# A change to a kernel

A Trainium2 kernel in Tile. Each change is traced through the code before it is run; then its result is given, and at the end why.

## The inputs

From the reference program:

~~~python
D_MODEL = 1024
BATCH = 1
SEQ = 2048
DEPTH = 1
HEAD_DIM = 64
N_HEADS = D_MODEL // HEAD_DIM
N_SB_HEADS = N_HEADS // 2
N_CA_HEADS = N_HEADS - N_SB_HEADS
D_SB = N_SB_HEADS * HEAD_DIM
D_CA = N_CA_HEADS * HEAD_DIM
D_IN = 3 * D_SB + 3 * D_CA
D_FF = 4 * D_MODEL
CHUNK = 64
LEFT_CHUNKS = 8
BAND = (LEFT_CHUNKS + 1) * CHUNK
REL_CLIP = 128
N_REL = 2 * REL_CLIP + 1
Q_BLOCK = 128
EPS = 1e-6
NEG_INF = -1e30
kernel_name = "hybrid_stickbreak_chunkrel_adaln_encoder"
_drawn_inputs = setup_inputs
def setup_inputs(seed: int = 0) -> dict:
    key = jax.random.key(seed)
    ks = jax.random.split(key, 16)
    f32 = jnp.float32
    x = jax.random.normal(ks[0], (BATCH, SEQ, D_MODEL), f32)
    c = jax.random.normal(ks[1], (BATCH, D_MODEL), f32)
    g_norm1 = 1.0 + 0.01 * jax.random.normal(ks[2], (DEPTH, D_MODEL), f32)
    w_in = jax.random.normal(ks[3], (DEPTH, D_MODEL, D_IN), f32) * D_MODEL ** -0.5
    g_q = 1.0 + 0.01 * jax.random.normal(ks[4], (DEPTH, HEAD_DIM), f32)
    g_k = 1.0 + 0.01 * jax.random.normal(ks[5], (DEPTH, HEAD_DIM), f32)
    rel_bias = 0.1 * jax.random.normal(ks[6], (DEPTH, N_CA_HEADS, N_REL), f32)
    w_o = jax.random.normal(ks[7], (DEPTH, D_MODEL, D_MODEL), f32) * D_MODEL ** -0.5
    g_norm2 = 1.0 + 0.01 * jax.random.normal(ks[8], (DEPTH, D_MODEL), f32)
    w1 = jax.random.normal(ks[9], (DEPTH, D_MODEL, D_FF), f32) * D_MODEL ** -0.5
    w2 = jax.random.normal(ks[10], (DEPTH, D_FF, D_MODEL), f32) * D_FF ** -0.5
    w_ada = jax.random.normal(ks[11], (DEPTH, D_MODEL, 6 * D_MODEL), f32) * (0.5 * D_MODEL ** -0.5)
    b_ada = 0.01 * jax.random.normal(ks[12], (DEPTH, 6 * D_MODEL), f32)
    return {"x": x, "c": c, "g_norm1": g_norm1, "w_in": w_in, "g_q": g_q, "g_k": g_k,
            "rel_bias": rel_bias, "w_o": w_o, "g_norm2": g_norm2, "w1": w1, "w2": w2,
            "w_ada": w_ada, "b_ada": b_ada}
def setup_inputs(seed=0):
    import zlib
    import numpy as np
    out = dict(_drawn_inputs(seed))
    spreads = {}
    factors = {'g_norm1': 8.0, 'g_q': 8.0, 'g_k': 8.0, 'rel_bias': 8.0, 'g_norm2': 8.0, 'b_ada': 3.443}
    for name, (base, spread) in spreads.items():
        noise = np.random.default_rng([zlib.crc32(name.encode()), seed]).standard_normal(out[name].shape)
        drawn = base * np.exp(spread * noise) if base else spread * noise
        out[name] = __import__('jax').numpy.asarray(drawn.astype(out[name].dtype))
    for name, factor in factors.items():
        out[name] = (out[name] * factor).astype(out[name].dtype)
    return out
~~~

## The kernel

This version passes the check below. Parts that the changes do not touch are left out, as marked.

~~~python
from contextlib import ExitStack
from itertools import product
import concourse.bass as bass
import concourse.tile as tile
from concourse import mybir
from concourse.masks import make_identity
from concourse._compat import with_exitstack
F32 = mybir.dt.float32
F32R = mybir.dt.float32r
BF16 = mybir.dt.bfloat16
AF = mybir.ActivationFunctionType
ALU = mybir.AluOpType
AX = mybir.AxisListType
PSUM = bass.MemoryType.PSUM
DRAM = bass.MemoryType.DRAM
P = 128
S = 2048
D = 1024
HD = 64
NH = 8
DFF = 4096
KT = D // P
TB = 512
NTB = S // TB
CW = 256
NEG = -1e30
EPS = 1e-6
class Ordered:
    def __init__(self, tc, eng):
        self.tc, self.eng = tc, eng
    def __getattr__(self, name):
        f = getattr(self.eng, name)
        return lambda *x, **y: self.tc.keep_in_program_order(f(*x, **y))
class Later:
    def __init__(self):
        self.jobs = []
    def add(self, ticks, job):
        self.jobs.append([ticks, job])
    def tick(self):
        for j in self.jobs:
            j[0] -= 1
        now = [j for j in self.jobs if j[0] <= 0]
        self.jobs = [j for j in self.jobs if j[0] > 0]
        for j in now:
            j[1]()
    def flush(self):
        while self.jobs:
            self.jobs.pop(0)[1]()
@with_exitstack
def encoder_kernel(ctx, tc, xT, c, g1, g2, w_in, gqk, bias, w_o, w1, w2, w_ada, b_ada, out):
    nc = tc.nc
    act, dve, pool, sp = nc.scalar, nc.vector, nc.gpsimd, nc.sync
    pe = Ordered(tc, nc.tensor)
    osp = Ordered(tc, nc.sync)
    WIN = 640
    cpool = ctx.enter_context(tc.tile_pool(name="cpool", bufs=1))
    dram = ctx.enter_context(tc.tile_pool(name="dram", bufs=1, space=DRAM))
    hx = ctx.enter_context(ExitStack())
    hxp = hx.enter_context(tc.tile_pool(name="hxp", bufs=1))
    def scratch(name, shape, *counts):
        return {i: dram.tile(shape, F32, name=name + "_".join(map(str, i))) for i in product(*map(range, counts))}
    scr_q = scratch("scr_q", [P, 2, TB], 2, NTB, NH // 2)
    scr_k = scratch("scr_k", [2, P, TB], 2, NTB, NH // 2)
    scr_v = scratch("scr_v", [TB, NH // 2, 2 * HD], 2, NTB, 2)
    scr_m = scratch("scr_m", [P, TB], NTB, KT)
    scr_x = scratch("scr_x", [P, TB], NTB, KT)
    scr_w = scratch("scr_w", [P, KT, 2, CW], 12)
    scr_wo = scratch("scr_wo", [P, 2, KT, P], KT)
    scr_b = scratch("scr_b", [P, WIN], NH)
    scr_h = dram.tile([P, KT, 2, TB], F32, name="scr_h")
    ident = cpool.tile([P, P], F32, name="ident")
    make_identity(nc, ident)
    identb = cpool.tile([P, P], BF16, name="identb")
    dve.tensor_copy(identb, ident)
    maskb = cpool.tile([P, P], BF16, name="maskb")
    pool.memset(maskb, 0.0)
    pool.affine_select(
        out=maskb, in_=maskb, pattern=[[1, P]], base=0, channel_multiplier=-1,
        compare_op=ALU.is_gt, fill=NEG,
    )
    ones = cpool.tile([P, P], F32, name="ones")
    pool.memset(ones, 1.0)
    zero = cpool.tile([P, 1], F32, name="zero")
    pool.memset(zero, 0.0)
    mhalf = cpool.tile([P, 2 * NH], F32, name="mhalf")
    pool.memset(mhalf, -0.5)
    gcol = cpool.tile([P, 2, KT], F32, name="gcol")
    gqk_sb = cpool.tile([P, 2], F32, name="gqk_sb")
    gqk_s = cpool.tile([P, 2], F32, name="gqk_s")
    bcol = cpool.tile([P, 6 * KT], F32, name="bcol")
    mod = cpool.tile([P, 6 * KT], F32, name="mod")
    aff = cpool.tile([P, 2, KT], F32, name="aff")
    later = Later()
    def split(hi, lo, src, lo_eng=None):
        act.copy(hi, src)
        (lo_eng or dve).tensor_tensor(lo, src, hi.bitcast(F32), op=ALU.subtract)
    def rsqrt(y, v, t):
        n = v.shape[-1]
        pool.tensor_tensor(y, v, mhalf[:, :n], op=ALU.pow)
        dve.tensor_tensor(t, y, y, op=ALU.mult)
        dve.tensor_tensor(t, t, v, op=ALU.mult)
        dve.tensor_scalar(t, t, -0.5, 1.5, op0=ALU.mult, op1=ALU.add)
        dve.tensor_tensor(y, y, t, op=ALU.mult)
    def norm_sums(pl, src, tg, eng=None):
        acc = pl.tile([P, TB], F32, tag="nsa", name=f"nsa{tg}")
        for k in range(KT):
            x = src(k)
            if k == 0:
                act.activation(acc, x, AF.Square)
                continue
            sq = pl.tile([P, TB], F32, tag="nsq", name=f"nsq{tg}_{k}")
            act.activation(sq, x, AF.Square)
            (eng or dve).tensor_tensor(acc, acc, sq, op=ALU.add)
        return acc
    def norm_rstd(pl, pp, acc, tg):
        pv = pp.tile([P, TB], F32, tag="ps", name=f"pv{tg}")
        for i in range(4):
            pe.matmul(pv[:, i : i + 1], acc[:, i * P : (i + 1) * P], ones[:, 0:1], start=True, stop=True)
        v = pl.tile([P, 4], F32, tag="nv", name=f"nv{tg}")
        dve.tensor_scalar(v, pv[:, 0:4], 1.0 / D, EPS, op0=ALU.mult, op1=ALU.add)
        y = pl.tile([P, 4], F32, tag="ny", name=f"ny{tg}")
        t = pl.tile([P, 4], F32, tag="nt", name=f"nt{tg}")
        rsqrt(y, v, t)
        dg = pl.tile([P, 4, P], F32, tag="ndg", name=f"ndg{tg}", bufs=1)
        for i in range(4):
            dve.tensor_scalar_mul(dg[:, i, :], ident, y[:, i : i + 1])
        return dg
    def norm_spread(pl, pp, dg, tg):
        pr = pp.tile([P, TB], F32, tag="ps", name=f"pr{tg}")
        for i in range(4):
            pe.matmul(pr[:, i * P : (i + 1) * P], ones, dg[:, i, :], start=True, stop=True)
        r = pl.tile([P, TB], F32, tag="nsa", name=f"nr{tg}")
        dve.tensor_copy(r, pr)
        return r
    def norm_apply(which, x, k, dst, pl, tg):
        j = 3 * which * KT + k
        a, b = aff[:, which, k : k + 1], mod[:, j : j + 1]
        hi, lo = dst[:, k, 0, :], dst[:, k, 1, :]
        act.activation(hi, x, AF.Identity, scale=a, bias=b)
        y = pl.tile([P, TB], F32, tag="nsq", name=f"nap{tg}_{k}")
        dve.tensor_scalar(y, x, a, b, op0=ALU.mult, op1=ALU.add)
        dve.tensor_tensor(lo, y, hi.bitcast(F32), op=ALU.subtract)
    def mm3(ps, st_hi, st_lo, mv_hi, mv_lo, first, last):
        pe.matmul(ps, st_hi, mv_hi, start=first, stop=False)
        pe.matmul(ps, st_hi, mv_lo, start=False, stop=False)
        pe.matmul(ps, st_lo, mv_hi, start=False, stop=last)
    def store_qk(kind, ca, ps, pl, pair, tb, nm, g=None):
        st = pl.tile([P, 2, TB], F32R, tag="st", name=f"st{nm}")
        if g is None:
            split(st[:, 0, :], st[:, 1, :], ps)
        else:
            act.activation(st[:, 0, :], ps, AF.Copy, scale=g)
            dve.scalar_tensor_tensor(st[:, 1, :], ps, g, st[:, 0, :].bitcast(F32), op0=ALU.mult, op1=ALU.subtract)
        at = (ca, tb, pair)
        sp.dma_start(scr_k[at].rearrange("l d t -> d l t") if kind else scr_q[at], st.bitcast(F32))
    def store_v(ca, ps, pl, hf, tb, t2, nm):
        sv = pl.tile([P, 2, 4, 2, HD], F32R, tag="st", name=f"sv{nm}")
        split(sv[:, :, :, 0, :], sv[:, :, :, 1, :], ps.rearrange("p (t h d) -> p t h d", t=2, d=HD))
        sp.dma_start(
            scr_v[ca, tb, hf][t2 * 2 * P : (t2 + 1) * 2 * P].rearrange("(t p) h e -> p t (h e)", p=P),
            sv.rearrange("p t h l d -> p t (h l d)").bitcast(F32),
        )
    def residual(g, n, ps, xr):
        dve.scalar_tensor_tensor(xr, ps, mod[:, 2 * KT + n : 2 * KT + n + 1], xr, op0=ALU.mult, op1=ALU.add)
        sp.dma_start(scr_x[g, n], xr)
    def load_residual(g, n, pl):
        xr = pl.tile([P, TB], F32, tag="xr", name=f"xr{g}_{n}")
        sp.dma_start(xr, xT[n * P : (n + 1) * P, g * TB : (g + 1) * TB])
        return xr
    SBQK, CAQK, VALS = (2, 3, 0, 1), (6, 7, 8, 9), (4, 5, 10, 11)
    with ExitStack() as ph:
        adap = ph.enter_context(tc.tile_pool(name="adap", bufs=1))
        adaw = ph.enter_context(tc.tile_pool(name="adaw", bufs=4))
        xp = ph.enter_context(tc.tile_pool(name="xp", bufs=KT + 2))
        hp = ph.enter_context(tc.tile_pool(name="hp", bufs=1))
        np_ = ph.enter_context(tc.tile_pool(name="np_", bufs=2))
        wp = ph.enter_context(tc.tile_pool(name="wp", bufs=2))
        stp = ph.enter_context(tc.tile_pool(name="stp", bufs=4))
        pp = ph.enter_context(tc.tile_pool(name="ppA", bufs=8, space=PSUM))
        cb = adap.tile([P, D], F32, name="cb")
        cs = adap.tile([P, D], F32, name="cs")
        def ada_column(j, wa):
            m = mod[:, j : j + 1]
            dve.tensor_tensor_reduce(cb, wa, cs, 1.0, bcol[:, j : j + 1], ALU.mult, ALU.add, m)
        behind = Later()
        def ada(j, q=sp):
            wa = adaw.tile([P, D], F32, tag="wa", name=f"wa{j}")
            q.dma_start(wa, w_ada[j * P : (j + 1) * P, :])
            behind.add(2, lambda: ada_column(j, wa))
        def affine(which):
            sc = mod[:, (3 * which + 1) * KT : (3 * which + 2) * KT]
            dve.scalar_tensor_tensor(aff[:, which, :], sc, 1.0, gcol[:, which, :], op0=ALU.add, op1=ALU.mult)
        def load_raw(half, piece, q=sp):
            wr = wp.tile([P, KT, CW], F32, tag="wr", name=f"wr{half}_{piece}")
            q.dma_start(wr, w_in[piece])
            return wr
        def load_w(half, piece, q=sp, wr=None):
            if wr is None:
                wr = load_raw(half, piece, q)
            wh = wp.tile([P, KT, CW], F32R, tag="wh", name=f"wh{half}_{piece}")
            wl = wp.tile([P, KT, CW], F32R, tag="wl", name=f"wl{half}_{piece}")
            for k in (slice(0, KT // 2), slice(KT // 2, KT)):
                split(wh[:, k], wl[:, k], wr[:, k], pool)
            if q is sp:
                keep_w(half, piece, wh, wl)
            return wh, wl
        def keep_w(half, piece, wh, wl):
            if half == 0 and piece not in CAQK:
                for l, w in enumerate((wh, wl)):
                    sp.dma_start(scr_w[piece,][:, :, l, :], w.bitcast(F32))
        def project(piece, tb, ht, wh, wl):
# ... lines 212 to 214 left out
            if not ca and kind < 2:
                for n in range(2):
                    ps = pp.tile([P, TB], F32, tag="ps", name=f"pq{nm}_{n}")
                    cl = slice(n * P, (n + 1) * P)
                    for k in range(KT):
                        mm3(ps, wh[:, k, cl], wl[:, k, cl], ht[:, k, 0, :], ht[:, k, 1, :], k == 0, k == KT - 1)
                    store_qk(kind, 0, ps, stp, hf * 2 + n, tb, f"{nm}_{n}")
                    yield
                return
            if kind < 2:
                qh = stp.tile([P, 4, CW], F32, tag="qh", name=f"qh{nm}", bufs=2)
            for t2 in range(2):
                ps = pp.tile([P, TB], F32, tag="ps", name=f"pt{nm}_{t2}")
                for tt in range(2):
                    tl = slice((2 * t2 + tt) * P, (2 * t2 + tt + 1) * P)
                    for k in range(KT):
                        mm3(
                            ps[:, tt * CW : (tt + 1) * CW], ht[:, k, 0, tl], ht[:, k, 1, tl],
                            wh[:, k, :], wl[:, k, :], k == 0, k == KT - 1,
                        )
                if kind == 2:
# ... lines 236 to 238 left out
                sq = np_.tile([P, TB], F32, tag="nsq", name=f"csq{nm}_{t2}")
                act.activation(sq, ps, AF.Square)
                v = np_.tile([P, NH], F32, tag="cv", name=f"cv{nm}_{t2}")
                dve.tensor_reduce(v, sq.rearrange("p (h d) -> p h d", d=HD), axis=AX.X, op=ALU.add)
                dve.tensor_scalar(v, v, 1.0 / HD, EPS, op0=ALU.mult, op1=ALU.add)
                y = np_.tile([P, NH], F32, tag="cy", name=f"cy{nm}_{t2}")
                t = np_.tile([P, NH], F32, tag="ct", name=f"ct{nm}_{t2}")
# ... lines 246 to 252 left out
                if t2 == 1:
                    def turn(n):
                        pt = pp.tile([P, TB], F32, tag="ps", name=f"px{nm}_{n}")
                        for i in range(4):
                            pe.transpose(pt[:, i * P : (i + 1) * P], qh[:, i, n * P : (n + 1) * P], ident)
                        store_qk(
                            kind, 1, pt, stp, hf * 2 + n, tb, f"{nm}_{n}", gqk_s[:, kind : kind + 1],
                        )
# ... lines 261 to 263 left out
        def prepare_wo(n):
            raw = stp.tile([P, KT, P], F32, tag="bg", name=f"wo{n}", bufs=2)
            sp.dma_start(raw, w_o[n])
            def rest():
                hi = stp.tile([P, KT, P], F32R, tag="st", name=f"woh{n}")
                lo = stp.tile([P, KT, P], F32R, tag="st", name=f"wol{n}")
                split(hi, lo, raw)
                for l, w in enumerate((hi, lo)):
                    sp.dma_start(scr_wo[n,][:, l, :, :], w.bitcast(F32))
            behind.add(2, rest)
        def prepare_bias(h):
            b = stp.tile([P, WIN], F32, tag="bg", name=f"b{h}", bufs=2)
            sp.dma_start(b, bias[h])
            def rest():
                pool.memset(b[0:HD, WIN - HD :], NEG)
                pool.memset(b[HD:P, 0:HD], NEG)
                sp.dma_start(scr_b[h,], b)
            behind.add(2, rest)
        xts, hts, ws = {}, {}, {}
        def load_x(tb, q=sp):
            xts[tb] = []
            for k in range(KT):
                xt = xp.tile([P, TB], F32, tag="xt", name=f"xt{tb}_{k}")
                q.dma_start(xt, xT[k * P : (k + 1) * P, tb * TB : (tb + 1) * TB])
                xts[tb].append(xt)
        rts = {}
        def start_norm(tb, wait=3):
            tg = f"a{tb}"
            acc = norm_sums(np_, lambda k: xts[tb][k], tg)
            def second():
                dg = norm_rstd(np_, pp, acc, tg)
                def third():
                    rts[tb] = norm_spread(np_, pp, dg, tg)
                    def scale(ks):
                        for k in ks:
                            pool.tensor_tensor(xts[tb][k], xts[tb][k], rts[tb], op=ALU.mult)
                    if tb == 2:
                        scale(range(KT))
                    else:
                        for i in range(4):
                            behind.add(i, lambda ks=(2 * i, 2 * i + 1): scale(ks))
                later.add(3 if wait > 3 else min(2, wait), third)
            later.add(wait, second)
        def end_norm(tb, ht):
            hts[tb] = ht
            for k in range(KT):
                norm_apply(0, xts[tb][k], k, ht, np_, f"a{tb}")
        def h_tile(tb):
            if tb % 2:
                return hxp.tile([P, KT, 2, TB], F32R, tag="hx", name=f"ht{tb}")
            return hp.tile([P, KT, 2, TB], F32R, tag="hp", name=f"ht{tb}")
        act, dve, pool = (Ordered(tc, e) for e in (act, dve, pool))
        act.activation(cs[:, 0:1], zero, AF.Sigmoid)
        load_x(3, osp)
# ... lines 318 to 322 left out
        def load_first(k):
            if k % 2 == 0:
                wraw.append(wp.tile([P, 2, 3, CW], F32, tag="wr", name=f"wf{k}"))
            osp.dma_start(wraw[-1][:, k % 2], w_in[0:3, :, k, :].rearrange("g p c -> p g c"))
            for j in (KT + k, k):
                adas[j] = adaw.tile([P, D], F32, tag="wa", name=f"wa{j}")
                osp.dma_start(adas[j], w_ada[j * P : (j + 1) * P, :])
        for k in range(2):
            load_first(k)
        acc = norm_sums(np_, lambda k: xts[3][k], "a3")
        act.activation(cs, cb, AF.Sigmoid)
        dve.tensor_tensor(cs, cs, cb, op=ALU.mult)
        dg = norm_rstd(np_, pp, acc, "a3")
        r3 = norm_spread(np_, pp, dg, "a3")
        hts[3] = h_tile(3)
        wide = hp.tile([P, KT, 2, 2, CW], F32R, tag="hp", name="wide")
        wh2 = wp.tile([P, KT, CW], F32R, tag="wh", name="wh0_2")
        wl2 = wp.tile([P, KT, CW], F32R, tag="wl", name="wl0_2")
        ws[2] = (wh2, wl2)
        pss = [pp.tile([P, TB], F32, tag="ps", name=f"pq{p}_3_{n}") for p in first for n in range(2)]
        def first_w(k):
            wr = wraw[k // 2][:, k % 2]
            split(wide[:, k, 0, :, :], wide[:, k, 1, :, :], wr[:, 0:2, :], pool)
            split(wh2[:, k, :], wl2[:, k, :], wr[:, 2, :], pool)
        def first_x(k):
            x = xts[3][k]
            (dve if k < 2 else pool).tensor_tensor(x, x, r3, op=ALU.mult)
        first_w(0)
        first_w(1)
        for k in range(4):
            first_x(k)
        for k in range(KT):
# ... lines 355 to 360 left out
            )
            norm_apply(0, xts[3][k], k, hts[3], np_, "a3")
            if k + 2 < KT:
                first_w(k + 2)
            if k + 4 < KT:
                first_x(k + 4)
            for m, p in enumerate(first):
                hi, lo = (wh2[:, k], wl2[:, k]) if p == 2 else (wide[:, k, 0, p], wide[:, k, 1, p])
                for n in range(2):
# ... lines 370 to 373 left out
                    )
        act, dve, pool = nc.scalar, nc.vector, nc.gpsimd
        osp.dma_start(gcol[:, 1, :], g2)
        osp.dma_start(gqk_sb, gqk)
# ... lines 378 to 380 left out
        load_x(2, osp)
        for m, p in enumerate(first):
            for n in range(2):
                grp, hf = divmod(p, 2)
# ... lines 385 to 401 left out
        start_norm(2, 1)
        for n, (f, p, t) in enumerate(jobs):
            at = keys.index((f, p))
            for key in keys[at : at + 3]:
# ... lines 406 to 413 left out
                end_norm(2, h_tile(2))
                load_x(1)
            if (f, p, t) == (0, 4, 3):
                start_norm(1, 5)
            if (f, p, t) == (0, 10, 2):
                later.flush()
                behind.flush()
                end_norm(1, h_tile(1))
                load_x(0)
                start_norm(0, 5)
            if (f, p, t) == (1, 6, 1):
                later.flush()
                behind.flush()
                end_norm(0, h_tile(0))
                sp.dma_start(scr_h, hts[0].bitcast(F32))
            for _ in project(p, t, hts[t], *wts[f, p]):
                behind.tick()
                later.tick()
                credit += 3.0 * (f or p in CAQK)
                while todo and credit > 0:
                    cost, job = todo.pop(0)
                    job()
                    credit -= cost
        for _, job in todo:
            job()
        behind.flush()
        affine(1)
        later.flush()
    with ExitStack() as ph:
        kp = ph.enter_context(tc.tile_pool(name="kp", bufs=3))
        zp = ph.enter_context(tc.tile_pool(name="zp", bufs=2))
        op = ph.enter_context(tc.tile_pool(name="op", bufs=2))
        fp = ph.enter_context(tc.tile_pool(name="fp", bufs=3))
        ppz = ph.enter_context(tc.tile_pool(name="ppz", bufs=4, space=PSUM))
        ppo = ph.enter_context(tc.tile_pool(name="ppo", bufs=2, space=PSUM))
        ppd = ph.enter_context(tc.tile_pool(name="ppd", bufs=2, space=PSUM))
        ldq = pool
        def load_q(ca, h, g):
            q = kp.tile([P, 2, TB], F32R, tag="q", name=f"q{ca}_{h}_{g}", bufs=3)
            r = (h % 2) * HD
            for dup in range(2):
                ldq.dma_start(q[dup * HD : (dup + 1) * HD, :, :].bitcast(F32), scr_q[ca, g, h // 2][r : r + HD])
            return q
        def load_k(ca, h, tb, n, nm):
            k = kp.tile([P, n * TB], F32R, tag=f"k{ca}", name=f"k{ca}_{h}_{nm}", bufs=3)
            r = (h % 2) * HD
            for i in range(n):
                for l in range(2):
                    ldq.dma_start(
                        k[l * HD : (l + 1) * HD, i * TB : (i + 1) * TB].bitcast(F32),
                        scr_k[ca, tb + i, h // 2][l, r : r + HD],
                    )
            return k
        def load_v(ca, h, tb, n, nm):
            v = kp.tile([P, n * TB // P, 2 * HD], F32R, tag=f"v{ca}", name=f"v{ca}_{h}_{nm}", bufs=3 if ca == 0 else 2)
            for i in range(n):
                ldq.dma_start(
                    v[:, i * 4 : i * 4 + 4].bitcast(F32),
                    scr_v[ca, tb + i, h // 4][:, h % 4, :].rearrange("(b p) e -> p b e", p=P),
                )
            return v
        def finish(u):
            r = (u.h % 2) * HD
            q = HD - r
            if u.h % 2 == 0:
                pend["o"] = op.tile([P, TB], F32, tag="o", name=f"o{u.nm}")
            o = pend["o"]
            tmp = op.tile([P, TB], F32, tag="otmp", name=f"otmp{u.nm}")
            act.copy(tmp[r : r + HD, :], u.acc[q : q + HD, :])
            dve.tensor_tensor(o[r : r + HD, :], u.acc[r : r + HD, :], tmp[r : r + HD, :], op=ALU.add)
            if u.h % 2:
                sp.dma_start(scr_m[u.g, u.ca * 4 + u.h // 2], o)
        pend = {"na": 0}
        atiles = [op.tile([P, TB + 1], F32, name=f"asig{i}", bufs=1) for i in range(3)]
        class Unit:
            def __init__(self, h, g, first, last):
                self.h, self.g, self.first, self.last = h, g, first, last
                self.nm = f"{self.ca}_{h}_{g}"
                self.ws = []
                self.wt = {}
            def transposes(self, j):
                kb, q0, q1 = self.blocks[j]
                nm = f"{self.nm}_{kb}"
                wt = ppz.tile([P, TB], F32, tag="z", name=f"wt{nm}")
                for qi in range(q0, q1):
                    pe.transpose(wt[:, qi * P : (qi + 1) * P], self.weights(qi, kb), ident)
                self.wt[j] = wt
            def parts(self, j):
                kb, q0, q1 = self.blocks[j]
                nm = f"{self.nm}_{kb}"
                wt = self.wt[j]
                wh = zp.tile([P, TB], F32R, tag="wth", name=f"wth{nm}", bufs=4)
                wl = zp.tile([P, TB], F32R, tag="wtl", name=f"wtl{nm}", bufs=4)
                cols = slice(q0 * P, q1 * P)
                split(wh[:, cols], wl[:, cols], wt[:, cols])
                self.wt[j] = (wh, wl, cols, kb)
            def values(self, j):
                if j == 0 and self.first:
                    pend["acc"] = ppo.tile([P, TB], F32, tag="acc", name=f"acc{self.nm}")
                self.acc = pend["acc"]
                wh, wl, cols, kb = self.wt.pop(j)
                end = self.last and j == len(self.blocks) - 1
                pe.matmul(self.acc[:, cols], self.v[:, kb, :], wh[:, cols], start=self.first and j == 0, stop=False)
                pe.matmul(self.acc[:, cols], self.v[:, kb, :], wl[:, cols], start=False, stop=end)
                if end:
                    soon.append(lambda: finish(self))
        class SB(Unit):
            ca = 0
            def __init__(self, h, g, c):
                self.c = c
                super().__init__(h, g, c == g, c == NTB - 1)
                self.nm += f"_{c}"
                self.diag = c == g
                self.weight = 0.6 if self.diag else 1.0
                self.blocks = [(kb, 0, kb + 1 if self.diag else 4) for kb in (3, 2, 1, 0)]
            def load(self):
                if self.first:
                    pend["q"] = load_q(0, self.h, self.g)
                    pend["last"] = [None] * 4
                self.q = pend["q"]
                self.carry = pend["last"]
                self.k = load_k(0, self.h, self.c, 1, f"{self.g}_{self.c}")
            def load_values(self):
                self.v = load_v(0, self.h, self.c, 1, f"{self.g}_{self.c}")
            def scores(self, qi):
                nm = f"{self.nm}_{qi}"
                c0 = qi * P if self.diag else 0
                n = TB - c0
                self.z = z = ppz.tile([P, TB], F32, tag="z", name=f"z{nm}")
                qs = slice(qi * P, (qi + 1) * P)
                pe.matmul(z[:, :n], self.q[:, 0, qs], self.k[:, c0:], start=True, stop=False)
                pe.matmul(z[:, :n], self.q[:, 1, qs], self.k[:, c0:], start=False, stop=not self.diag)
                if self.diag:
                    pe.matmul(z[:, :P], identb, maskb, start=False, stop=True)
            def soft1(self, qi):
# ... lines 549 to 554 left out
                b = zp.tile([P, TB], F32, tag="w", name=f"b{nm}", bufs=12)
                pt = zp.tile([P, TB + 1], F32, tag="p", name=f"p{nm}", bufs=6)
# ... lines 557 to 561 left out
                )
                pool.tensor_tensor(b[:, :n], b[:, :n], pt[:, :n], op=ALU.mult)
                self.carry[qi] = pt[:, n : n + 1]
                self.ws.append((b, c0))
            def soft2(self, qi):
                pass
            def weights(self, qi, kb):
                w, c0 = self.ws[qi]
                return w[:, kb * P - c0 : (kb + 1) * P - c0]
        class CA(Unit):
            ca = 1
            def __init__(self, h, g):
                super().__init__(h, g, True, True)
                self.weight = 1.6 * (1 if g < NTB - 1 else 0.55)
                self.nk = min(2 * TB, S - g * TB)
                order = [3] + [kb for kb in (4, 2, 1, 0, 5, 6, 7) if kb < self.nk // P]
                self.blocks = [(kb, max(0, kb - 4), min(4, kb + 1)) for kb in order]
            def load(self):
                h, g, nk = self.h, self.g, self.nk
                self.q = load_q(1, h, g)
                self.k = load_k(1, h, g, nk // TB, f"{g}")
                self.bt = op.tile([P, WIN], F32, tag="bias", name=f"bias{h}_{g}", bufs=2)
                sp.dma_start(self.bt, scr_b[h,])
            def load_values(self):
                self.v = load_v(1, self.h, self.g, self.nk // TB, f"{self.g}")
            def size(self, qi):
                n = min(WIN, self.nk - qi * P)
                return n, min(n, TB)
            def scores(self, qi):
                nm = f"{self.nm}_{qi}"
                n, hn = self.size(qi)
                if qi == 0 and n > hn:
                    self.tails = ppz.tile([P, TB], F32, tag="z", name=f"ct{nm}")
                    for i in range(STEPS):
                        t = self.tails[:, i * P : (i + 1) * P]
                        ks = slice(i * P + TB, i * P + WIN)
                        for l in range(2):
                            pe.matmul(t, self.q[:, l, i * P : (i + 1) * P], self.k[:, ks], start=l == 0, stop=l == 1)
                self.z = z = ppz.tile([P, TB], F32, tag="z", name=f"cz{nm}")
                ks = slice(qi * P, qi * P + hn)
                for l in range(2):
                    pe.matmul(z[:, :hn], self.q[:, l, qi * P : (qi + 1) * P], self.k[:, ks], start=l == 0, stop=l == 1)
            def tail(self, qi):
                nm = f"{self.nm}_{qi}"
                n, hn = self.size(qi)
                s = zp.tile([P, WIN], F32, tag="p", name=f"s{nm}", bufs=6)
                m = 3e38
                if n > hn:
                    m = op.tile([P, 1], F32, tag="m0", name=f"m{nm}_0", bufs=4)
                    t = self.tails[:, qi * P : (qi + 1) * P]
                    dve.tensor_tensor_reduce(s[:, hn:n], t, self.bt[:, hn:n], -1.0, 3e38, ALU.add, ALU.min, m)
                self.sm[qi] = (s, m)
            def soft1(self, qi):
                nm = f"{self.nm}_{qi}"
                n, hn = self.size(qi)
                if qi == 0:
                    self.sm = {}
                    self.tail(0)
                self.s, m = self.sm.pop(qi)
                self.m = op.tile([P, 1], F32, tag="m1", name=f"m{nm}_1", bufs=4)
                dve.tensor_tensor_reduce(
                    self.s[:, :hn], self.z[:, :hn], self.bt[:, :hn], -1.0, m, ALU.add, ALU.min, self.m
                )
                if qi < STEPS - 1:
                    self.tail(qi + 1)
            def soft2(self, qi):
                nm = f"{self.nm}_{qi}"
                n = min(WIN, self.nk - qi * P)
                e = zp.tile([P, WIN], F32, tag="w", name=f"e{nm}", bufs=12)
                l = op.tile([P, 1], F32, tag="l", name=f"l{nm}", bufs=4)
                r = op.tile([P, 1], F32, tag="r", name=f"r{nm}", bufs=4)
                act.activation(e[:, :n], self.s[:, :n], AF.Exp, bias=self.m, scale=-1.0, accum_out=l)
                self.ws.append(e)
                def scale():
                    dve.reciprocal(r, l)
                    pool.tensor_tensor(e[:, :n], e[:, :n], r.to_broadcast([P, n]), op=ALU.mult)
                first.append(scale)
            def weights(self, qi, kb):
                return self.ws[qi][:, (kb - qi) * P : (kb - qi + 1) * P]
        RESTS = {"pause": 3, "wait": 4, "next": 1, "start": 10}
        def fill_qkv(tb, ht, pieces):
            if ht is None:
                ht = hxp.tile([P, KT, 2, TB], F32R, tag="hx", name=f"fht{tb}")
                sp.dma_start(ht.bitcast(F32), scr_h)
            def load(piece, i):
                w = fp.tile([P, KT // 2, 2, CW], F32R, tag="ow", name=f"fw{tb}_{piece}_{i}")
                sp.dma_start(w.bitcast(F32), scr_w[piece,][:, i * 4 : i * 4 + 4, :, :])
                return w
            nxt = [load(pieces[0], i) for i in range(2)]
            yield "wait" if tb == 0 else "start"
            for n, piece in enumerate(pieces):
                grp, hf = divmod(piece, 2)
                w, nxt = nxt, []
                for j in range(2):
                    nm = f"f{tb}_{piece}_{j}"
                    ps = ppd.tile([P, TB], F32, tag="ps", name=f"p{nm}")
                    last = 0 if grp < 2 else 1
                    for tt in range(last + 1):
                        tl = slice((2 * j + tt) * P, (2 * j + tt + 1) * P)
                        for k in range(KT):
                            if n + 1 < len(pieces) and j and tt == last and k in (0, 4):
                                nxt.append(load(pieces[n + 1], k // 4))
                            wk = w[k // 4][:, k % 4]
                            for i, (a, b) in enumerate(((0, 0), (0, 1), (1, 0))):
                                flags = {"start": k == 0 and i == 0, "stop": k == KT - 1 and i == 2}
                                if grp < 2:
# ... lines 668 to 672 left out
                    def keep():
                        if grp < 2:
                            store_qk(grp, 0, ps, fp, hf * 2 + j, tb, nm)
                        else:
                            store_v(grp // 3, ps, fp, hf, tb, j, nm)
                        if j:
                            have.add((piece, tb))
                    yield keep
        def outproj(g):
            mx = hxp.tile([P, KT, 2, TB], F32R, tag="hx", name=f"mx{g}")
            mo = {}
            def fetch(k):
                mo[k] = fp.tile([P, TB], F32, tag="xs", name=f"mo{g}_{k}", bufs=3)
                sp.dma_start(mo[k], scr_m[g, k])
            def load(n):
                w = fp.tile([P, 2, KT, P], F32R, tag="ow", name=f"ow{g}_{n}")
                sp.dma_start(w.bitcast(F32), scr_wo[n,])
                return w, load_residual(g, n, fp)
            def part(k):
                split(mx[:, k, 0, :], mx[:, k, 1, :], mo[k], pool)
                if k + 3 < KT:
                    fetch(k + 3)
# ... lines 695 to 702 left out
            for n in range(KT):
# ... lines 704 to 706 left out
                ps = ppd.tile([P, TB], F32, tag="ps", name=f"po{g}_{n}")
                for k in range(KT):
                    if n == 0 and k + 2 < KT:
                        part(k + 2)
                    for i, (l, m) in enumerate(((0, 0), (0, 1), (1, 0))):
                        pe.matmul(
                            ps, w[:, l, k, :], mx[:, k, m, :], start=k == 0 and i == 0, stop=k == KT - 1 and i == 2
# ... lines 714 to 716 left out
        LAG = 8
        STEPS = 4
        AVLAG = 3
        CAP = 5
# ... lines 721 to 731 left out
        def fill(part):
# ... lines 733 to 736 left out
            while credit >= 1 and filler and not rest:
                got = next(filler[0], None)
                if got is None:
                    filler.pop(0)
                elif callable(got):
                    soon.append(got)
                    rest = 1
                elif got in RESTS:
# ... lines 745 to 748 left out
        def force(f):
            got = next(f, None)
            if callable(got):
                got()
            return got is not None
        def drain():
            for f in filler:
                while force(f):
                    pass
        def load(u):
            need = (10, 11) if u.ca else (2, 3, 0, 1) + ((4, 5) if u.g == 0 else ())
            if u.g < 2:
                while not all((p, u.g) in have for p in need):
                    for job in soon:
                        job()
                    soon.clear()
                    force(filler[0])
            u.load()
        def value(u, j):
            u.values(j)
            if u.ca and u.h == NH - 1 and u.last and j == len(u.blocks) - 1 and u.g > 1:
                filler.append(outproj(u.g))
        VST = 2
        AHEAD = 2
# ... lines 773 to 775 left out
        for a in atiles:
            nc.gpsimd.memset(a[:, 0:1], 1.0)
        act, dve, pool = (Ordered(tc, e) for e in (act, dve, pool))
        steps = [(u, st) for u in units for st in range(STEPS)]
        units[0].scores(0)
        for i in range(len(steps) + LAG):
# ... lines 782 to 796 left out
                back.transposes(j)
            if front is not None:
                front.soft1(fs)
            while first:
                first.pop(0)()
            for j in js:
                back.parts(j)
                late.append((back, j))
            if front is not None:
                front.soft2(fs)
            for job in done:
                job()
            while len(late) > AVLAG:
                value(*late.pop(0))
            if i + 1 < len(steps):
                u, st = steps[i + 1]
                u.scores(st)
            fill(front.weight if front else 0.6)
        for u, j in late:
            value(u, j)
        for job in soon:
            job()
        drain()
        act, dve, pool = nc.scalar, nc.vector, nc.gpsimd
    hx.close()
    FC = 4
    with ExitStack() as ph:
        x2p = ph.enter_context(tc.tile_pool(name="x2p", bufs=2))
        mwp = ph.enter_context(tc.tile_pool(name="mwp", bufs=2))
        h2p = ph.enter_context(tc.tile_pool(name="h2p", bufs=2))
        tp = ph.enter_context(tc.tile_pool(name="tp", bufs=2))
        hdp = ph.enter_context(tc.tile_pool(name="hdp", bufs=FC + 2))
        pp = ph.enter_context(tc.tile_pool(name="ppM", bufs=8, space=PSUM))
        x2, h2 = {}, {}
        def load_x2(tb):
            x2[tb] = x2p.tile([P, KT, TB], F32, tag="x2", name=f"x2_{tb}")
            for k in range(KT):
                sp.dma_start(x2[tb][:, k, :], scr_x[tb, k])
        def start_norm2(tb, wait):
            tg = f"m{tb}"
            def load(k, i):
                x = tp.tile([P, TB], F32, tag="xs", name=f"xs{tb}_{k}_{i}", bufs=3)
                sp.dma_start(x, scr_x[tb, k])
                return x
            acc = norm_sums(tp, lambda k: load(k, 0), tg)
            def second():
                dg = norm_rstd(tp, pp, acc, tg)
                def third():
                    r = norm_spread(tp, pp, dg, tg)
                    h2[tb] = h2p.tile([P, KT, 2, TB], F32R, tag="h2", name=f"h2_{tb}")
                    for k in range(KT):
                        x = load(k, 1)
                        pool.tensor_tensor(x, x, r, op=ALU.mult)
                        norm_apply(1, x, k, h2[tb], tp, tg)
                later.add(2, third)
            later.add(wait, second)
        def wpiece(src, nm):
            n = src.shape[1]
            wr = mwp.tile([P, KT, P], F32, tag="wr", name=f"mwr{nm}")
            sp.dma_start(wr[:, :n, :], src)
            w = mwp.tile([P, 2, KT, P], F32R, tag="ow", name=f"mw{nm}")
            split(w[:, 0, :n, :], w[:, 1, :n, :], wr[:, :n, :])
            return w
        def hidden(tb, f, w, hd):
            ps = pp.tile([P, TB], F32, tag="ps", name=f"p1_{tb}_{f}")
            for k in range(KT):
                mm3(ps, w[:, 0, k, :], w[:, 1, k, :], h2[tb][:, k, 0, :], h2[tb][:, k, 1, :], k == 0, k == KT - 1)
            r = tp.tile([P, TB], F32, tag="r", name=f"r{tb}_{f}")
            act.activation(r, ps, AF.Relu)
            dve.tensor_tensor(r, r, r, op=ALU.mult)
            split(hd[:, tb % 2, 0, :], hd[:, tb % 2, 1, :], r)
        def down(tb, fc, n, w, hid):
            ps = pp.tile([P, TB], F32, tag="ps", name=f"p2_{tb}_{fc}_{n}")
            for fi in range(FC):
                h = hid[fi][:, tb % 2]
                mm3(ps, w[:, 0, fi, :], w[:, 1, fi, :], h[:, 0, :], h[:, 1, :], fi == 0, fi == FC - 1)
            acc = x2[tb][:, n, :]
            dve.scalar_tensor_tensor(acc, ps, mod[:, 5 * KT + n : 5 * KT + n + 1], acc, op0=ALU.mult, op1=ALU.add)
        mxa = [x2p.tile([P, KT // 2, 2, TB], F32R, tag="x2", name=f"mxa{i}") for i in range(2)]
        mxb = [hdp.tile([P, 2, 2, TB], F32R, tag="hd", name=f"mxb{i}") for i in range(KT // 2)]
# ... lines 877 to 881 left out
        def out_piece(t, n, k, ps):
            hi, lo = places[t](k)
            mm3(ps, ows[n][:, 0, k, :], ows[n][:, 1, k, :], hi, lo, k == 0, k == KT - 1)
        for n in range(2):
            ows[n] = mwp.tile([P, 2, KT, P], F32R, tag="ow", name=f"mwo{n}")
        mo = h2p.tile([P, 2, KT, TB], F32, tag="h2", name="mo")
# ... lines 888 to 893 left out
        def split_mixed(t, k, eng):
            hi, lo = places[t](k)
            act.copy(hi, mo[:, t, k, :])
            eng.tensor_tensor(lo, mo[:, t, k, :], hi.bitcast(F32), op=ALU.subtract)
        for k in range(KT):
            split_mixed(1, k, dve if k % 2 else pool)
        pss = [pp.tile([P, TB], F32, tag="ps", name=f"po1_{n}") for n in range(2)]
        for k in range(KT):
# ... lines 902 to 912 left out
        for i, (t, n) in enumerate(order):
            xr = load_residual(t, n, tp)
            ps = pp.tile([P, TB], F32, tag="ps", name=f"po{t}_{n}")
# ... lines 916 to 918 left out
            if t == 0 and ahead:
                m = ahead.pop(0)
                ows[m] = wpiece(w_o[m], f"o{m}")
            if i < 2:
                for k in range(4 * i, 4 * i + 4):
                    split_mixed(0, k, pool)
            if i == 0:
                start_norm2(3, 5)
# ... lines 927 to 929 left out
        NFC = DFF // P // FC
        pieces = []
        for mb in (1, 0):
            for fc in range(NFC):
                pieces += [(w1[fc * FC + i], f"1_{mb}_{fc}_{i}") for i in range(FC)]
                pieces += [(w2[n, :, fc * FC : (fc + 1) * FC, :], f"2_{mb}_{fc}_{n}") for n in range(KT)]
        ready = [wpiece(*pieces.pop(0))]
        def take():
            if pieces:
                ready.append(wpiece(*pieces.pop(0)))
            return ready.pop(0)
        for mb in (1, 0):
            ta, tb = 2 * mb + 1, 2 * mb
            for fc in range(NFC):
                fs = [fc * FC + i for i in range(FC)]
                hid = [hdp.tile([P, 2, 2, TB], F32R, tag="hd", name=f"hd{mb}_{f}") for f in fs]
                end = fc == NFC - 1
                for i in range(0, FC, 2):
                    w = [take(), take()]
                    jobs = [(j, t) for j in range(2) for t in (ta, tb)]
                    if fc == 0 and i == 0:
                        jobs = [(j, t) for t in (ta, tb) for j in range(2)]
                    for n, (j, t) in enumerate(jobs):
                        if fc == 0 and i == 0 and n == 2:
                            later.flush()
# ... lines 955 to 973 left out
def _lay_out(i):
    import numpy as np
    rel = np.clip(np.arange(640)[None, :] - np.arange(P)[:, None], -128, 128) + 128
    col = lambda v: v.reshape(-1, P).T
    return {
        "xT": i["x"][0, ::-1].T,
        "c": i["c"][0],
# ... lines 981 to 991 left out
def kernel(**inputs):
# ... lines 993 to 997 left out
    for name, a in _lay_out({k: np.asarray(v) for k, v in inputs.items()}).items():
        a = np.ascontiguousarray(a)
        arrays[f"in_{name}_dram"] = a
        args[name] = nc.dram_tensor(f"in_{name}_dram", a.shape, mybir.dt.from_np(a.dtype), kind="ExternalInput").ap()
    out = nc.dram_tensor("out_0_dram", (D, S), F32, kind="ExternalOutput").ap()
# ... lines 1003 to 1005 left out
    got = r.results[0]["out_0_dram"]
    return np.ascontiguousarray(got.T[::-1])[None]
~~~

## The check

Each version is built for the chip and then run in the instruction-level simulator with its race detector on. The run must end, and the outputs must be finite and agree with the reference within bounds. A version can fail by a data race, a semaphore race, a deadlock, NaN or inf, wrong values, a read of memory that it has not written, or a refusal by the build. The simulator fills memory that was never written with NaN and refuses most reads of bytes that still belong to an earlier tile. Tile gives a tile its slot at its first write; tiles of one tag take their slots in the order in which the code first writes them, while other ready work may be reordered; a deadlock over slots is found when the kernel is built. The race detector takes semaphore waits and drains, with what follows from them, as order. Queue order serves between TensorE's matmuls and transposes, except in the row-tile case below; on another engine it does not order a compute instruction's write after an earlier compute instruction's read, whatever the distance. It also counts as data races, when nothing orders them, two engines on one PSUM bank and 32-partition quadrant, reads included; two matmuls from different row tiles of one tiling mode into one bank and quadrant; and two Pool instructions in which different Q7 cores both read or both write the same 16 partitions, the cores being counted from each operand's start partition. A wait on an engine's compute instruction covers its earlier compute instructions. Most reads of SBUF or PSUM bytes last written under another tensor's name are refused, padding included.

## Change 1, to the kernel above

~~~diff
--- before.py
+++ after.py
@@ -90,6 +90,12 @@
     bcol = cpool.tile([P, 6 * KT], F32, name="bcol")
     mod = cpool.tile([P, 6 * KT], F32, name="mod")
     aff = cpool.tile([P, 2, KT], F32, name="aff")
+    cols = cpool.tile([P, 184], F32, name="cols")
+    pool.memset(cols, 0.0)
+    small = {t: [cols[:, 8 * (4 * i + j) : 8 * (4 * i + j) + 1] for j in range(4)] for i, t in enumerate(("m0", "m1", "l", "r"))}
+    def column(tag):
+        small[tag].append(small[tag].pop(0))
+        return small[tag][-1]
     later = Later()
     def split(hi, lo, src, lo_eng=None):
         act.copy(hi, src)
@@ -173,9 +179,9 @@
         adaw = ph.enter_context(tc.tile_pool(name="adaw", bufs=4))
         xp = ph.enter_context(tc.tile_pool(name="xp", bufs=KT + 2))
         hp = ph.enter_context(tc.tile_pool(name="hp", bufs=1))
-        np_ = ph.enter_context(tc.tile_pool(name="np_", bufs=2))
         wp = ph.enter_context(tc.tile_pool(name="wp", bufs=2))
         stp = ph.enter_context(tc.tile_pool(name="stp", bufs=4))
+        np_ = ph.enter_context(tc.tile_pool(name="np_", bufs=2))
         pp = ph.enter_context(tc.tile_pool(name="ppA", bufs=8, space=PSUM))
         cb = adap.tile([P, D], F32, name="cb")
         cs = adap.tile([P, D], F32, name="cs")
@@ -441,9 +447,10 @@
         later.flush()
     with ExitStack() as ph:
         kp = ph.enter_context(tc.tile_pool(name="kp", bufs=3))
+        fp = ph.enter_context(tc.tile_pool(name="fp", bufs=3))
+        wtp = ph.enter_context(tc.tile_pool(name="wtp", bufs=4))
         zp = ph.enter_context(tc.tile_pool(name="zp", bufs=2))
         op = ph.enter_context(tc.tile_pool(name="op", bufs=2))
-        fp = ph.enter_context(tc.tile_pool(name="fp", bufs=3))
         ppz = ph.enter_context(tc.tile_pool(name="ppz", bufs=4, space=PSUM))
         ppo = ph.enter_context(tc.tile_pool(name="ppo", bufs=2, space=PSUM))
         ppd = ph.enter_context(tc.tile_pool(name="ppd", bufs=2, space=PSUM))
@@ -502,8 +509,8 @@
                 kb, q0, q1 = self.blocks[j]
                 nm = f"{self.nm}_{kb}"
                 wt = self.wt[j]
-                wh = zp.tile([P, TB], F32R, tag="wth", name=f"wth{nm}", bufs=4)
-                wl = zp.tile([P, TB], F32R, tag="wtl", name=f"wtl{nm}", bufs=4)
+                wh = wtp.tile([P, TB], F32R, tag="wth", name=f"wth{nm}")
+                wl = wtp.tile([P, TB], F32R, tag="wtl", name=f"wtl{nm}")
                 cols = slice(q0 * P, q1 * P)
                 split(wh[:, cols], wl[:, cols], wt[:, cols])
                 self.wt[j] = (wh, wl, cols, kb)
@@ -607,7 +614,7 @@
                 s = zp.tile([P, WIN], F32, tag="p", name=f"s{nm}", bufs=6)
                 m = 3e38
                 if n > hn:
-                    m = op.tile([P, 1], F32, tag="m0", name=f"m{nm}_0", bufs=4)
+                    m = column("m0")
                     t = self.tails[:, qi * P : (qi + 1) * P]
                     dve.tensor_tensor_reduce(s[:, hn:n], t, self.bt[:, hn:n], -1.0, 3e38, ALU.add, ALU.min, m)
                 self.sm[qi] = (s, m)
@@ -618,7 +625,7 @@
                     self.sm = {}
                     self.tail(0)
                 self.s, m = self.sm.pop(qi)
-                self.m = op.tile([P, 1], F32, tag="m1", name=f"m{nm}_1", bufs=4)
+                self.m = column("m1")
                 dve.tensor_tensor_reduce(
                     self.s[:, :hn], self.z[:, :hn], self.bt[:, :hn], -1.0, m, ALU.add, ALU.min, self.m
                 )
@@ -628,8 +635,8 @@
                 nm = f"{self.nm}_{qi}"
                 n = min(WIN, self.nk - qi * P)
                 e = zp.tile([P, WIN], F32, tag="w", name=f"e{nm}", bufs=12)
-                l = op.tile([P, 1], F32, tag="l", name=f"l{nm}", bufs=4)
-                r = op.tile([P, 1], F32, tag="r", name=f"r{nm}", bufs=4)
+                l = column("l")
+                r = column("r")
                 act.activation(e[:, :n], self.s[:, :n], AF.Exp, bias=self.m, scale=-1.0, accum_out=l)
                 self.ws.append(e)
                 def scale():
@@ -824,8 +831,8 @@
         x2p = ph.enter_context(tc.tile_pool(name="x2p", bufs=2))
         mwp = ph.enter_context(tc.tile_pool(name="mwp", bufs=2))
         h2p = ph.enter_context(tc.tile_pool(name="h2p", bufs=2))
+        hdp = ph.enter_context(tc.tile_pool(name="hdp", bufs=FC + 2))
         tp = ph.enter_context(tc.tile_pool(name="tp", bufs=2))
-        hdp = ph.enter_context(tc.tile_pool(name="hdp", bufs=FC + 2))
         pp = ph.enter_context(tc.tile_pool(name="ppM", bufs=8, space=PSUM))
         x2, h2 = {}, {}
         def load_x2(tb):
~~~

### Trace

1. The diff, hunk by hunk.
   - `cpool` gains `cols`, [P, 184] F32, zeroed by Pool. `small` holds four single-column slices per name, and `column(tag)` rotates them.
   - Phase A: `np_` is opened after `wp` and `stp`.
   - Phase B: `fp` moves ahead of `zp` and `op`, and a new pool `wtp` (bufs=4) is added.
   - `parts`: tags `wth` and `wtl` move from `zp` to `wtp`.
   - `tail`, `soft1`, `soft2`: `m`, `self.m`, `l` and `r` come from `column` instead of `op` tiles with bufs=4.
   - Phase C: `hdp` is opened before `tp`.

2. Indices of `cols`. The expression is `8 * (4 * i + j)`. For i=0 it gives 0, 8, 16, 24; for i=1, 32 to 56; for i=3, j=3, 120. The highest slice is 120:121, inside 184. No two names share a column. Starts are 32 bytes apart and aligned for fp32. `parts` assigns its own local `cols = slice(...)`, but `column` reads only `small`, which was built earlier, so the name does not interfere.

3. Rotation. `append(pop(0))` then `[-1]` returns column 0, then 1, 2, 3, then 0 again. Does any value need to survive more than three later calls?
   - `m0`: `tail(0)` runs in `soft1(0)` and is read there. `tail(1)` is written at the end of step 0 and read in step 1; `tail(2)` and `tail(3)` likewise. At most one value is pending.
   - `m1`: written in `soft1(qi)`, read by the Exp in `soft2(qi)` in the same trip.
   - `l` and `r`: taken in `soft2`, used by `scale`, which `while first: first.pop(0)()` runs one trip later. The fifth call comes at least four CA trips after the first. SB trips between them call no `column`, yet they also empty `first`.
   In program order every read precedes the overwrite.

4. Ordering on reuse. The slot releases of the old `op` tiles are gone; what replaces them is access tracking on the one tile `cols` (read after write, write after read, write after write).
   - `m0` is written and read by Vector. Its rewrite comes at least three trips after the read. Between them, `reciprocal` for the reading trip waits for the Exp that consumed that trip's `self.m`, so the Vector read had completed. This holds even without a wait of its own.
   - `m1`: Vector rewrites after the Activation read, and the same `reciprocal`, which reads `l` from that Exp, sits earlier on Vector.
   - `l`: Exp at trip i+4 rewrites what `reciprocal` at i+1 read. That Exp waits for the `s` and `m` made by Vector at i+4, which come after the reciprocal, and a wait covers earlier ones.
   - `r`: Vector rewrites what the Pool multiply read. This cross-engine write after read is on overlapping bytes of one tile and gets a tracked wait.
   No unordered pair appears.

5. Initial bytes. Each name is written before its read: `m` by `tensor_tensor_reduce`, `l` by `accum_out=l`, `r` by `reciprocal`. The Pool memset precedes them all, under the same tensor name. `accum_out` used to receive a fresh tile that nothing had zeroed, so the passing version shows it overwrites; zeros beforehand change nothing. At g=3, `nk`=512, no tail exists and `m = 3e38` stays an immediate.

6. Operand legality. `tensor_tensor_reduce` already takes a column slice `mod[:, j : j + 1]` as its result in `ada_column`. A [P, 1] SBUF pointer as bias or scalar is legal on Activation and Vector. `r.to_broadcast([P, n])` is now called on a slice, not on a whole tile. Slices elsewhere carry the same view methods (`bitcast`, `rearrange`); no printed line calls `to_broadcast` on one. The broadcast step of 0 along the free dimension stays the same. All starts are partition 0, so no quadrant mismatch appears.

7. Space in phase B, per partition, with small tiles rounded to 32 bytes.
   - `cpool` before: 512+256+256+512+32+64+64+32+32+192+192+64 = 2208. With `cols` (736) it is 2944, which is 23 × 128.
   - `hxp` 32768. `kp`: 12288+6144+12288+6144+8192 = 45056.
   - `fp`: `ow` 24576, `xs` 6144, `xr` 6144, `st` 12288 = 49152.
   - `wtp`: 2 × 4 × 2048 = 16384.
   - `zp`: `w` 12 × 2560 = 30720, `p` 6 × 2560 = 15360, together 46080.
   - `op`: `o` and `otmp` 8192, three `asig` at 2080 = 6240, `bias` 5120 = 19552.
   Sum 211936. The Trainium skill gives about 208 KiB usable on trn2, 212992 bytes, leaving 1056. The old sum was 211936 − 736 + 16 × 32 = 211712, so growth is 224 bytes. Hidden lines of `soft1` might hold another small tile; the verdict does not rest on them. The narrow margin remains a risk.

8. Space in phase A: 2944 + 32768 + `adap` 8192 + `adaw` 16384 + `xp` 20480 + `hp` 32768 + `wp` 49152 + `stp` 32768 + `np_` about 10624 = 206080. It fits with about 6.9 KB left. Phase C: 2944 + 32768 + 24576 + 65536 + 49152 + about 24768 = 199744, which also fits.

9. Pool reordering. Can a moved pool expose stale bytes or a cyclic slot wait? Slot counts per tag are unchanged: `wth` and `wtl` still have 4, now from the pool's default. `values` reads `wh[:, cols]`, the same columns `split` wrote; for the SB diagonal at kb=0 that is columns 0:128 on both sides. First writes still occur in code order. Across phases, a region's new owner waits for the old tiles' release wherever the address lands. The stacks close in reverse order and each pool is used only inside its phase.

10. Deadlock through `cols`. Even if tracking treated the whole tile as one object, every edge it adds would point backward in program order, as do the `Ordered` edges, so these edges alone form no cycle. Removing four `op` tags only removes slot waits.

11. Weighing. No race, stale read or changed value was found. The riskiest new access is the Vector rewrite of an `r` column after the Pool multiply; overlap tracking on `cols` closes it, with four-deep rotation. The remaining doubt is a build refusal over phase B space, where 224 bytes are added against 1056 left. The forecast is a pass.

Verdict before the run: it passes the check (chance of passing: 88 in 100).

### Result

The version passed the check. It also gave the right result on a Trainium2 chip.

## Why change 1 passed

A near version was refused by the build:

~~~text
ValueError: Not enough space for pool "op" with 19.59375 kb per partition, max_allocated=0 in MemoryType.SB. There was 18.96875 kb per partition left
  Pool allocated at kernel.py:449
  line 1007, in kernel: encoder_kernel(tc, **args, out=out)
~~~

From that version to this one:

~~~diff
--- before.py
+++ after.py
@@ -91,6 +91,10 @@
     mod = cpool.tile([P, 6 * KT], F32, name="mod")
     aff = cpool.tile([P, 2, KT], F32, name="aff")
-    fill_to = cpool.tile([P, 440], F32, name="fill_to")
-    pool.memset(fill_to[:, 0:1], 0.0)
+    cols = cpool.tile([P, 184], F32, name="cols")
+    pool.memset(cols, 0.0)
+    small = {t: [cols[:, 8 * (4 * i + j) : 8 * (4 * i + j) + 1] for j in range(4)] for i, t in enumerate(("m0", "m1", "l", "r"))}
+    def column(tag):
+        small[tag].append(small[tag].pop(0))
+        return small[tag][-1]
     later = Later()
     def split(hi, lo, src, lo_eng=None):
@@ -611,5 +615,5 @@
                 m = 3e38
                 if n > hn:
-                    m = op.tile([P, 1], F32, tag="m0", name=f"m{nm}_0", bufs=4)
+                    m = column("m0")
                     t = self.tails[:, qi * P : (qi + 1) * P]
                     dve.tensor_tensor_reduce(s[:, hn:n], t, self.bt[:, hn:n], -1.0, 3e38, ALU.add, ALU.min, m)
@@ -622,5 +626,5 @@
                     self.tail(0)
                 self.s, m = self.sm.pop(qi)
-                self.m = op.tile([P, 1], F32, tag="m1", name=f"m{nm}_1", bufs=4)
+                self.m = column("m1")
                 dve.tensor_tensor_reduce(
                     self.s[:, :hn], self.z[:, :hn], self.bt[:, :hn], -1.0, m, ALU.add, ALU.min, self.m
@@ -632,6 +636,6 @@
                 n = min(WIN, self.nk - qi * P)
                 e = zp.tile([P, WIN], F32, tag="w", name=f"e{nm}", bufs=12)
-                l = op.tile([P, 1], F32, tag="l", name=f"l{nm}", bufs=4)
-                r = op.tile([P, 1], F32, tag="r", name=f"r{nm}", bufs=4)
+                l = column("l")
+                r = column("r")
                 act.activation(e[:, :n], self.s[:, :n], AF.Exp, bias=self.m, scale=-1.0, accum_out=l)
                 self.ws.append(e)
~~~

The place nearest to breaking is SBUF space in the attention phase, where `op` now opens after `fp`, `wtp` and `zp`. In the near version `fill_to`, [P, 440] F32, costs 1760 bytes and the four column tags stay in `op`. That pool then needs 19552 + 4 × 4 × 32 = 20064 bytes, which is the message's 19.59375 kb. Only 18.96875 kb, 19424 bytes, was left: 640 short.

This version replaces `fill_to` with `cols = cpool.tile([P, 184], F32, name="cols")`, 736 bytes, which frees 1024, and `column(...)` takes 512 out of `op`. So 20448 bytes are left for 19552, a margin of 896. The smaller `op` alone would still miss by 128; removing `fill_to` alone would fit (neither was run). The deciding rule, that a pool must fit in what the open pools leave, comes from the message.

Sharing one tile also holds. The 16 slices start 32 bytes apart, up to column 120, and each name rotates over four. `scale` reads `l` and `r` one trip after `soft2` takes them, before the fourth later call brings the column back. The Vector rewrite of `r` after Pool's multiply touches the same bytes of one tile, so Tile's tracking orders it.

The trace in hindsight. Steps 7, 3 and 4 decided it: space, rotation and reuse order. Step 7 is false in "212992 bytes, leaving 1056". The near version's pools before `op` sum to 193408 by the trace's own method; with 19424 left, 212832 bytes are available to these counts, so 896 remain. Whether the other 160 are an unseen allocation or a lower limit is not shown. Its `op` sum, 19552, is confirmed: adding 512 gives the message's figure, so the doubt about another small `op` tile in the left-out lines of `soft1` is settled. The build also settles the doubt in step 6 about `to_broadcast` on a slice.

To carry over. When per-trip column tiles move into a shared tile or pools are reordered near the SBUF limit, add every open pool in bytes with small tiles rounded to 32, and check that each column's rotation outlasts its deferred readers.
